# A change to a kernel

A Trainium2 kernel in Tile. Each change is traced through the code before it is run; then its result is given, and at the end why.

## The inputs

From the reference program:

~~~python
D_MODEL = 1024
BATCH = 1
SEQ = 2048
DEPTH = 1
PLE_DIM = 256
EXPAND = 2
D_MIX = EXPAND * D_MODEL
GLA_WIDTH = D_MIX // 2
GLA_HEADS = 4
GLA_KEY_WIDTH = GLA_WIDTH // 2
GLA_HEAD_K = GLA_KEY_WIDTH // GLA_HEADS
GLA_HEAD_V = GLA_WIDTH // GLA_HEADS
GLA_GATE_RANK = 16
GLA_GATE_NORMALIZER = 16.0
GLA_CHUNK = 64
SSD_WIDTH = D_MIX - GLA_WIDTH
SSD_HEAD_DIM = 64
SSD_HEADS = SSD_WIDTH // SSD_HEAD_DIM
SSD_GROUPS = 2
SSD_HEADS_PER_GROUP = SSD_HEADS // SSD_GROUPS
SSD_STATE = 128
SSD_CONV = 4
SSD_CHUNK = 64
SSD_CONV_DIM = SSD_WIDTH + 2 * SSD_GROUPS * SSD_STATE
EPS = 1e-6
SPLIT_SIZES = (GLA_KEY_WIDTH, GLA_KEY_WIDTH, GLA_WIDTH, GLA_WIDTH, GLA_GATE_RANK, SSD_WIDTH, SSD_CONV_DIM, SSD_HEADS)
D_IN_PROJ = sum(SPLIT_SIZES)
kernel_name = 'hymba_gla_ssd_hybrid_block'
_first_inputs = setup_inputs
_narrow_inputs = setup_inputs
~~~

The reference program's inputs, by name, type and shape:

~~~text
x: float32 [1, 2048, 1024]
p: float32 [1, 1, 2048, 256]
norm_w: float32 [1, 1024]
w_in: float32 [1, 1024, 5664]
gla_gate_up: float32 [1, 16, 512]
gla_gate_b: float32 [1, 512]
gla_norm_w: float32 [1, 256]
conv_w: float32 [1, 4, 1536]
conv_b: float32 [1, 1536]
dt_bias: float32 [1, 16]
a_log: float32 [1, 16]
d_skip: float32 [1, 16]
ssd_norm_w: float32 [1, 1024]
w_out: float32 [1, 2048, 1024]
w_pe: float32 [1, 256, 1024]
w_pe_gate: float32 [1, 1024, 1024]
pe_norm_w: float32 [1, 1024]
final_norm_w: float32 [1024]
~~~

## The kernel

This version passes the check below.

~~~python
from contextlib import ExitStack
import concourse.bass as bass
from concourse import mybir
from concourse._compat import with_exitstack
F32 = mybir.dt.float32
F32R = mybir.dt.float32r
BF16 = mybir.dt.bfloat16
I32 = mybir.dt.int32
AF = mybir.ActivationFunctionType
ALU = mybir.AluOpType
PSUM = bass.MemoryType.PSUM
DRAM = bass.MemoryType.DRAM
P = 128
D = 1024
KT = D // P
TB = 512
NT = TB // P
EPS = 1e-6
GH = 4
SCALE_K = P ** -0.5
C_NW, C_PW, C_FW, C_SW, C_GW, C_D, C_CW, C_CB, C_DTB, C_AL = 0, 8, 16, 24, 32, 34, 42, 90, 102, 118
C_N = 134
M_ID, M_TRI, M_ONE, M_N = 0, 128, 256, 384
SB = {"tmp": 6, "wraw": 2, "whi": 4, "wlo": 4, "rb": 1, "urb": 1, "v": 2, "bc": 2, "sg": 1, "qm": 2, "km": 2, "kn": 1, "st": 2,
      "bt": 1, "ctl": 1, "xs": 1, "cb": 1, "bn": 1, "xd": 2, "xe": 1, "ec": 1, "em": 4, "sq": 1, "lrT": 1}
T_B, T_C, T_XS, T_Z, T_Q, T_K = 0, 2, 4, 12, 20, 24
@with_exitstack
def hybrid_kernel(ctx, tc, x_nat, x_t, p_t, w_t, w_n0, w_n, w_o, w_g, w_p, prm, gup, cst, out):
    nc = tc.nc
    mm = nc.tensor.matmul
    act = nc.scalar.activation
    tt = nc.vector.tensor_tensor
    stt = nc.vector.scalar_tensor_tensor
    NB = x_t.shape[0]
    const = ctx.enter_context(tc.tile_pool(name="const", bufs=1))
    state = ctx.enter_context(tc.tile_pool(name="state", bufs=1))
    big = ctx.enter_context(tc.tile_pool(name="big", bufs=1))
    wp = ctx.enter_context(tc.tile_pool(name="wp", bufs=2))
    sb = ctx.enter_context(tc.tile_pool(name="sb", bufs=2))
    sm = ctx.enter_context(tc.tile_pool(name="sm", bufs=2))
    psd = ctx.enter_context(tc.tile_pool(name="psd", bufs=4, space=PSUM))
    pss = ctx.enter_context(tc.tile_pool(name="pss", bufs=4, space=PSUM))
    dr = ctx.enter_context(tc.tile_pool(name="dr", bufs=2, space=DRAM))
    cf = const.tile([P, M_N], F32, name="cf")
    pr = const.tile([P, C_N], F32, name="pr")
    nc.sync.dma_start(out=pr, in_=prm)
    ht0 = big.tile([P, KT, TB], F32, name="ht", tag="ht")
    for k in range(4):
        nc.sync.dma_start(out=ht0[:, k, :], in_=x_t[0, :, k, :])
    ident = cf[:, M_ID:M_ID + P]
    tri = cf[:, M_TRI:M_TRI + P]
    ones = cf[:, M_ONE:M_ONE + P]
    rst = const.tile([P, TB], BF16, name="rst")
    nc.vector.memset(rst, 1.0)
    nc.vector.memset(rst.rearrange("p (a b) -> p a b", b=P)[:, :, 0:1], 0.0)
    rst = const.tile([P, TB], BF16, name="rst")
    maski = const.tile([P, P], I32, name="maski")
    eps1 = const.tile([P, 1], F32, name="eps1")
    nc.vector.memset(eps1, EPS)
    eps4 = const.tile([P, 1], F32, name="eps4")
    nc.vector.memset(eps4, 4.0 * EPS)
    aneg = const.tile([P, 16], F32, name="aneg")
    act(out=aneg[:, 0:1], in_=eps1, func=AF.Ln)
    hcw = const.tile([P, 60], F32, name="hcw")
    hgw = const.tile([P, 2], F32, name="hgw")
    gst = const.tile([P, 512], F32R, name="gst")
    def late_consts():
        nc.gpsimd.memset(rst, 1.0)
        nc.gpsimd.memset(rst.rearrange("p (a b) -> p a b", b=P)[:, :, 0:1], 0.0)
        nc.vector.tensor_copy(out=maski, in_=tri)
        nc.vector.tensor_scalar_mul(out=hcw, in0=pr[:, C_CW:C_CW + 60], scalar1=0.5)
        nc.vector.tensor_scalar_mul(out=hgw, in0=pr[:, C_GW:C_GW + 2], scalar1=0.5)
        graw = sb.tile([P, 512], F32, name="graw", tag="tmp", bufs=SB["tmp"])
        nc.sync.dma_start(out=graw, in_=gup)
        nc.scalar.copy(out=gst, in_=graw)
        for r in (32, 96):
            tt(out=gst[r:r + 32], in0=graw[r:r + 32], in1=gst[r:r + 32].bitcast(F32), op=ALU.subtract)
    def first_loads():
        for k in range(4, KT):
            nc.sync.dma_start(out=ht0[:, k, :], in_=x_t[0, :, k, :])
        nc.sync.dma_start(out=cf, in_=cst)
    lrn = state.tile([P, NT, 4, 32], F32, name="lrn")
    nc.gpsimd.memset(lrn, 0.0)
    nc.gpsimd.memset(lrn[:, :, 0:2, 16:17], 1.0)
    am = state.tile([P, NT, P], F32, name="am")
    nc.gpsimd.memset(am, 0.0)
    halo = state.tile([P, 12, 3], F32, name="halo")
    nc.gpsimd.memset(halo, 0.0)
    gT = []
    for h in range(GH):
        t = state.tile([P, 256], F32, name=f"gT{h}")
        nc.gpsimd.memset(t, 0.0)
        gT.append(t)
    sS = []
    for g in range(2):
        t = state.tile([P, 512], F32, name=f"sS{g}")
        nc.gpsimd.memset(t, 0.0)
        sS.append(t)
    gD = []
    for h in range(GH):
        t = sm.tile([P, NT + 1], F32, name="gD", tag=f"gD{h}", bufs=2)
        nc.gpsimd.memset(t, 0.0)
        gD.append(t)
    LAST_TAGS = {KT - 4: ("qm", "km", "qm", "km"), KT - 3: ("em", "em", "em", "em")}
    plan = []
    for b in range(NB):
        def natural(src):
            plan.extend((src[i], 1152 if src is w_n0 else 1024, None) for i in range(2))
        def tseq(lst, tags=None):
            plan.extend((s, 1024, tags) for s in lst)
        def oseq(q):
            plan.extend((w_o[q, i], 1024, None) for i in range(4))
        natural(w_n0)
        tseq([w_t[T_B], w_t[T_C]] + [w_t[T_XS + i] for i in range(2)])
        natural(w_n[0])
        tseq([w_t[T_XS + i] for i in range(2, 4)])
        tseq([w_t[T_Q], w_t[T_K]])
        natural(w_n[1])
        tseq([w_t[T_Z + i] for i in range(4)])
        natural(w_n[2])
        tseq([w_t[T_Q + 1], w_t[T_K + 1]])
        tseq([w_t[T_B + 1], w_t[T_C + 1]])
        oseq(2)
        tseq([w_t[T_XS + 4 + i] for i in range(2)])
        natural(w_n[3])
        tseq([w_t[T_XS + 4 + i] for i in range(2, 4)])
        natural(w_n[4])
        tseq([w_t[T_Q + 2], w_t[T_K + 2]])
        oseq(0)
        natural(w_n[5])
        natural(w_n[6])
        tseq([w_t[T_Q + 3], w_t[T_K + 3]])
        tseq([w_t[T_Z + 4 + i] for i in range(4)])
        oseq(1)
        oseq(3)
        for i in range(8):
            if i % 4 == 0:
                tseq([w_p[i // 4]])
            tseq([w_g[i]], LAST_TAGS.get(i) if b == NB - 1 else None)
    ready = []
    cursor = [0]
    def prep_w():
        if cursor[0] == len(plan):
            return
        src, n, tags = plan[cursor[0]]
        cursor[0] += 1
        raw = wp.tile([P, n], F32, name="wraw", tag="wraw", bufs=SB["wraw"])
        nc.sync.dma_start(out=raw, in_=src)
        res = []
        hn = n // 2
        for i in range(2):
            pool, th, tl = (sb, tags[2 * i], tags[2 * i + 1]) if tags else (wp, "whi", "wlo")
            hi = pool.tile([P, hn], F32R, name="whi", tag=th, bufs=SB[th])
            lo = pool.tile([P, hn], F32R, name="wlo", tag=tl, bufs=SB[tl])
            s = raw[:, i * hn:(i + 1) * hn]
            nc.scalar.copy(out=hi, in_=s)
            tt(out=lo, in0=s, in1=hi.bitcast(F32), op=ALU.subtract)
            res.append((hi, lo))
        ready.append(res)
    def take_w():
        while len(ready) < 2 and cursor[0] < len(plan):
            prep_w()
        return ready.pop(0)
    side = []
    def step():
        for g in list(side):
            try:
                next(g)
            except StopIteration:
                side.remove(g)
    def drain(g):
        while g in side:
            step()
    def dense_t(rhi, rlo, n=TB, wt=None):
        ps = psd.tile([P, TB], F32, name="psd")[:, 0:n]
        wt = wt or take_w()
        for i in range(2):
            hi, lo = wt[i]
            for kk in range(4):
                k = 4 * i + kk
                sl = slice(kk * P, (kk + 1) * P)
                mm(out=ps, lhsT=hi[:, sl], rhs=rhi(k), start=(k == 0), stop=False)
                mm(out=ps, lhsT=hi[:, sl], rhs=rlo(k), start=False, stop=False)
                mm(out=ps, lhsT=lo[:, sl], rhs=rhi(k), start=False, stop=(k == KT - 1))
        return ps
    def dense_n(n, ug):
        per = 2 if n == 256 else 1
        banks = [psd.tile([P, TB], F32, name="psd") for _ in range(NT // per)]
        outs = [banks[t // per][:, (t % per) * n:(t % per + 1) * n] for t in range(NT)]
        for i in range(2):
            wt = take_w()
            for t in range(NT):
                for kk in range(4):
                    k = 4 * i + kk
                    hi, lo = wt[kk // 2]
                    sl = slice((kk % 2) * n, (kk % 2 + 1) * n)
                    ts = slice(t * P, (t + 1) * P)
                    first = k == 0 and t % per == 0
                    last = k == KT - 1
                    mm(out=outs[t], lhsT=ug(0, k)[:, ts], rhs=hi[:, sl], start=first, stop=False,
                       skip_group_check=True)
                    mm(out=outs[t], lhsT=ug(0, k)[:, ts], rhs=lo[:, sl], start=False, stop=False,
                       skip_group_check=True)
                    mm(out=outs[t], lhsT=ug(1, k)[:, ts], rhs=hi[:, sl], start=False, stop=last,
                       skip_group_check=True)
            if i == 0:
                step()
        return banks, outs
    def rsqrt_tiny(s, n, scale, eps):
        ms = sm.tile([P, n], F32, name="ms", tag="ms")
        nc.vector.tensor_scalar(out=ms, in0=s, scalar1=scale, scalar2=eps, op0=ALU.mult, op1=ALU.add)
        y = sm.tile([P, n], F32, name="yy", tag="yy")
        sh = sm.tile([P, n], I32, name="sh", tag="sh")
        nc.vector.tensor_scalar(out=sh, in0=ms.bitcast(I32), scalar1=1, scalar2=None,
                                op0=ALU.logical_shift_right)
        nc.vector.tensor_scalar(out=y.bitcast(I32), in0=sh, scalar1=-1, scalar2=0x5F3759DF,
                                op0=ALU.mult, op1=ALU.add)
        q = sm.tile([P, n], F32, name="qq", tag="qq")
        for _ in range(3):
            tt(out=q, in0=y, in1=y, op=ALU.mult)
            stt(out=q, in0=q, scalar=-0.5, in1=ms, op0=ALU.mult, op1=ALU.mult)
            stt(out=y, in0=q, scalar=1.5, in1=y, op0=ALU.add, op1=ALU.mult)
        return y
    def rstd_ln(ps, scale, eps_ap, n=TB, tag="rb"):
        ms = sb.tile([P, n], F32, name="rms", tag="tmp", bufs=SB["tmp"])
        act(out=ms, in_=ps, func=AF.Identity, scale=scale, bias=eps_ap)
        y = sb.tile([P, n], F32, name="rbc", tag=tag, bufs=SB[tag])
        act(out=y, in_=ms, func=AF.Ln)
        act(out=y, in_=y, func=AF.Exp, scale=-0.5)
        q = sb.tile([P, n], F32, name="rq", tag="tmp", bufs=SB["tmp"])
        act(out=q, in_=y, func=AF.Square)
        stt(out=q, in0=q, scalar=-0.5, in1=ms, op0=ALU.mult, op1=ALU.mult)
        stt(out=y, in0=q, scalar=1.5, in1=y, op0=ALU.add, op1=ALU.mult)
        return y
    def sum_bc(*parts, n=TB):
        ps = pss.tile([P, TB], F32, name="pss")[:, 0:n]
        for i, a in enumerate(parts):
            mm(out=ps, lhsT=ones, rhs=a, start=(i == 0), stop=(i == len(parts) - 1))
        return ps
    class SumSq:
        def __init__(self, eng=None):
            self.acc = None
            self.eng = eng or nc.gpsimd
        def add(self, src, cs=slice(0, TB), last=False):
            if self.acc is None:
                self.acc = sb.tile([P, TB], F32, name="sq0", tag="sq", bufs=SB["sq"])
                act(out=self.acc, in_=src, func=AF.Square)
                return
            sq = sb.tile([P, cs.stop - cs.start], F32, name="sqt", tag="tmp", bufs=SB["tmp"])
            act(out=sq, in_=src, func=AF.Square)
            if last:
                return (self.acc[:, cs], sq)
            self.eng.tensor_tensor(out=self.acc[:, cs], in0=self.acc[:, cs], in1=sq, op=ALU.add)
    def u_scale_steps(b, res):
        ss = sm.tile([P, NT], F32, name="uss", tag="uss")
        for t in range(NT):
            xn = wp.tile([P, D], F32, name="xn", tag="wraw", bufs=SB["wraw"])
            nc.sync.dma_start(out=xn, in_=x_nat[b * TB + t * P:b * TB + (t + 1) * P, :])
            act(out=xn, in_=xn, func=AF.Square, accum_out=ss[:, t:t + 1])
            if t % 2:
                yield
        rs = rsqrt_tiny(ss, NT, 1.0 / D, EPS)
        dg = sb.tile([P, NT, P], F32, name="dg", tag="tmp", bufs=SB["tmp"])
        for t in range(NT):
            nc.vector.tensor_scalar_mul(out=dg[:, t, :], in0=ident, scalar1=rs[:, t:t + 1])
        yield
        ps = sum_bc(dg.rearrange("p a b -> p (a b)"))
        rb = sb.tile([P, TB], F32, name="urb", tag="urb", bufs=SB["urb"])
        nc.scalar.copy(out=rb, in_=ps)
        res.append(rb)
    def u_steps(b, rb, res, src=None):
        u = big.tile([P, 2, KT, TB], F32R, name="u", tag="u")
        res.append(u)
        for k in range(KT):
            xp = sb.tile([P, TB], F32, name="xp", tag="tmp", bufs=SB["tmp"])
            if src is None:
                nc.sync.dma_start(out=xp, in_=x_t[b, :, k, :])
            stt(out=xp, in0=xp if src is None else src[:, k, :], scalar=pr[:, C_NW + k:C_NW + k + 1], in1=rb, op0=ALU.mult, op1=ALU.mult)
            nc.scalar.copy(out=u[:, 0, k, :], in_=xp)
            eng = nc.gpsimd if src is None or k % 2 else nc.vector
            eng.tensor_tensor(out=u[:, 1, k, :], in0=xp, in1=u[:, 0, k, :].bitcast(F32), op=ALU.subtract)
            yield
    def conv_silu(ps, cc, dst):
        acc = sb.tile([P, TB], F32, name="acc", tag="tmp", bufs=SB["tmp"])
        w = lambda j: hcw[:, cc * 4 + j:cc * 4 + j + 1]
        act(out=acc, in_=ps, func=AF.Identity, scale=w(3), bias=hcw[:, 48 + cc:49 + cc])
        for j in (2, 1, 0):
            s = 3 - j
            stt(out=acc[:, s:TB], in0=ps[:, 0:TB - s], scalar=w(j), in1=acc[:, s:TB],
                op0=ALU.mult, op1=ALU.add)
            stt(out=acc[:, 0:s], in0=halo[:, cc, j:3], scalar=w(j), in1=acc[:, 0:s],
                op0=ALU.mult, op1=ALU.add)
        nc.vector.tensor_copy(out=halo[:, cc, :], in_=ps[:, TB - 3:TB])
        th = sb.tile([P, TB], F32, name="th", tag="tmp", bufs=SB["tmp"])
        act(out=th, in_=acc, func=AF.Tanh)
        stt(out=dst, in0=th, scalar=1.0, in1=acc, op0=ALU.add, op1=ALU.mult)
    def lr_steps(lrT, dtr, cx):
        lps = pss.tile([P, TB], F32, name="pss")
        for t in range(NT):
            nc.tensor.transpose(out=lps[:, t * P:(t + 1) * P], in_=lrn[:, t].rearrange("p a b -> p (a b)"),
                                identity=ident)
        nc.scalar.copy(out=lrT, in_=lps)
        tt(out=lrT[64:128], in0=lps[64:128], in1=lrT[64:128].bitcast(F32), op=ALU.subtract)
        NS = NT * 16
        flat = lambda a: a.rearrange("p a b -> p (a b)")
        dtf = flat(dtr)
        wk = sb.tile([P, 5, NS], F32, name="wk", tag="tmp", bufs=SB["tmp"])
        e, r, s1, s2, po = (wk[:, i, :] for i in range(5))
        act(out=e, in_=dtf, func=AF.Abs)
        act(out=e, in_=e, func=AF.Exp, scale=-1.0)
        nc.vector.tensor_scalar_add(out=r, in0=e, scalar1=2.0)
        nc.vector.reciprocal(out=r, in_=r)
        tt(out=s1, in0=e, in1=r, op=ALU.mult)
        tt(out=s2, in0=s1, in1=s1, op=ALU.mult)
        nc.vector.tensor_scalar_mul(out=po, in0=s2, scalar1=2.0 / 17)
        for c in (15, 13, 11, 9, 7, 5, 3):
            stt(out=po, in0=po, scalar=2.0 / c, in1=s2, op0=ALU.add, op1=ALU.mult)
        stt(out=po, in0=po, scalar=2.0, in1=s1, op0=ALU.add, op1=ALU.mult)
        dt = sm.tile([P, NT, 16], F32, name="dt", tag="dt", bufs=1)
        stt(out=flat(dt), in0=dtf, scalar=0.0, in1=po, op0=ALU.max, op1=ALU.add)
        dta = sm.tile([P, NT, 16], F32, name="dta", tag="dta", bufs=1)
        tt(out=dta, in0=dt, in1=aneg.unsqueeze(1).broadcast_to([P, NT, 16]), op=ALU.mult)
        yield
        yield
        yield
        cps = pss.tile([P, TB], F32, name="pss")
        mm(out=cps[:, 0:NS], lhsT=tri, rhs=flat(dta), start=True, stop=True)
        mm(out=cps[:, NS:2 * NS], lhsT=ones, rhs=flat(dta), start=True, stop=True)
        tps = pss.tile([P, TB], F32, name="pss")
        for t in range(NT):
            mm(out=tps[0:16, t * P:(t + 1) * P], lhsT=dta[:, t, :], rhs=tri, start=True, stop=True)
        ct = sb.tile([P, TB], F32, name="ct", tag="tmp", bufs=SB["tmp"])
        nc.vector.tensor_copy(out=ct[0:16], in_=tps[0:16])
        ect = sb.tile([P, TB], F32, name="ect", tag="tmp", bufs=SB["tmp"])
        act(out=ect[0:16], in_=tps[0:16], func=AF.Exp)
        cd = dr.tile([NT, 16, P], F32, name="cd")
        nc.gpsimd.dma_start(out=cd.rearrange("t h i -> h t i"), in_=ct[0:16].rearrange("h (t i) -> h t i", i=P))
        ecd = dr.tile([NT, 16, P], F32, name="ecd")
        nc.gpsimd.dma_start(out=ecd.rearrange("t h i -> h t i"), in_=ect[0:16].rearrange("h (t i) -> h t i", i=P))
        cum = sm.tile([P, NT, 16], F32, name="cum", tag="cum", bufs=1)
        nc.vector.tensor_copy(out=flat(cum), in_=cps[:, 0:NS])
        elast = sm.tile([P, NT, 16], F32, name="elast", tag="elast", bufs=1)
        act(out=flat(elast), in_=cps[:, NS:2 * NS], func=AF.Exp)
        dte = sm.tile([P, NT, 16], F32, name="dte", tag="dte", bufs=1)
        tt(out=flat(dte), in0=cps[:, NS:2 * NS], in1=flat(cum), op=ALU.subtract)
        act(out=flat(dte), in_=flat(dte), func=AF.Exp)
        cx.update(dt=dt, cum=cum, elast=elast, dte=dte, cd=cd, ecd=ecd)
    def loga_steps(lrT, heads, bcs):
        for h in heads:
            gps = pss.tile([P, TB], F32, name="pss")
            mm(out=gps, lhsT=gst[:, h * P:(h + 1) * P], rhs=lrT, start=True, stop=True)
            e = sb.tile([P, TB], F32, name="ge", tag="tmp", bufs=SB["tmp"])
            act(out=e, in_=gps, func=AF.Abs)
            act(out=e, in_=e, func=AF.Exp, scale=-1.0)
            act(out=e, in_=e, func=AF.Ln, bias=1.0)
            stt(out=e, in0=gps, scalar=0.0, in1=e, op0=ALU.min, op1=ALU.subtract)
            bc = sb.tile([P, NT, P], F32, name="bc", tag="bc", bufs=SB["bc"])
            nc.vector.tensor_tensor_scan(out=bc.rearrange("p a b -> p (a b)"), data0=rst, data1=e,
                                         initial=0.0, op0=ALU.mult, op1=ALU.add)
            bcs[h] = bc
        yield
    def gla_decay(h, bc):
        b63 = sm.tile([P, NT], F32, name="b63", tag="b63")
        nc.vector.tensor_copy(out=b63, in_=bc[:, :, 63])
        gd = sm.tile([P, NT + 1], F32, name="gD", tag=f"gD{h}", bufs=2)
        nc.vector.tensor_copy(out=gd[:, 0:1], in_=gD[h][:, NT:NT + 1])
        tt(out=gd[:, 1:NT + 1], in0=bc[:, :, P - 1], in1=b63, op=ALU.subtract)
        gD[h] = gd
        fs = sm.tile([P, NT], F32, name="fs", tag="fs")
        tt(out=fs, in0=gd[:, 0:NT], in1=b63, op=ALU.add)
        act(out=fs, in_=fs, func=AF.Exp, scale=1.0 / 16)
        tt(out=bc, in0=bc, in1=b63.unsqueeze(2).broadcast_to([P, NT, P]), op=ALU.subtract)
        qm = sb.tile([P, NT, P], F32, name="qm", tag="qm", bufs=SB["qm"])
        km = sb.tile([P, NT, P], F32, name="km", tag="km", bufs=SB["km"])
        act(out=qm, in_=bc, func=AF.Exp, scale=1.0 / 16)
        act(out=km, in_=bc, func=AF.Exp, scale=-1.0 / 16)
        return fs, qm, km
    def gla_steps(h, v, sg, fs, qm, km, mq):
        sps = pss.tile([P, TB], F32, name="pss")
        tps = pss.tile([P, TB], F32, name="pss")
        for t in range(NT):
            mm(out=sps[:, t * P:(t + 1) * P], lhsT=km[:, t, :], rhs=qm[:, t, :], start=True, stop=True)
        nc.vector.copy_predicated(out=am, mask=maski.unsqueeze(1).broadcast_to([P, NT, P]),
                                  data=sps.rearrange("p (a b) -> p a b", b=P))
        for t in range(NT):
            nc.tensor.transpose(out=tps[:, t * P:(t + 1) * P], in_=km[:, t, :], identity=ident)
        kn = sb.tile([P, NT, P], F32, name="kn", tag="kn", bufs=SB["kn"])
        nc.scalar.copy(out=kn.rearrange("p a b -> p (a b)"), in_=tps)
        yield
        ss = sm.tile([P, NT], F32, name="gss", tag="gss")
        rs_in = []
        for i in range(2):
            ops = pss.tile([P, TB], F32, name="pss")
            ups = pss.tile([P, TB], F32, name="pss")
            rs_in.append(ops)
            for j in range(2):
                t = 2 * i + j
                cs = slice(j * 256, (j + 1) * 256)
                mm(out=ups[:, cs], lhsT=kn[:, t, :], rhs=v[:, t, :], start=True, stop=True)
                st = sb.tile([P, 256], F32, name="st", tag="st", bufs=SB["st"])
                act(out=st, in_=gT[h], func=AF.Copy, scale=fs[:, t:t + 1])
                tt(out=gT[h], in0=st, in1=ups[:, cs], op=ALU.add)
                mm(out=ops[:, cs], lhsT=am[:, t, :], rhs=v[:, t, :], start=True, stop=False)
                mm(out=ops[:, cs], lhsT=qm[:, t, :], rhs=st, start=False, stop=True)
                act(out=st, in_=ops[:, cs], func=AF.Square, accum_out=ss[:, t:t + 1])
            if i == 0:
                yield
        rs = rsqrt_tiny(ss, NT, 1.0 / 256, EPS)
        for t in range(NT):
            stt(out=sg[:, t, :], in0=rs_in[t // 2][:, (t % 2) * 256:(t % 2 + 1) * 256],
                scalar=rs[:, t:t + 1], in1=sg[:, t, :], op0=ALU.mult, op1=ALU.mult)
        yield
        for e2 in range(2):
            ps = pss.tile([P, TB], F32, name="pss")
            for t in range(NT):
                nc.tensor.transpose(out=ps[:, t * P:(t + 1) * P], in_=sg[:, t, e2 * P:(e2 + 1) * P],
                                    identity=ident)
            kt = 2 * (h % 2) + e2
            w = hgw[:, e2:e2 + 1]
            act(out=mq[:, 0, kt, :], in_=ps, func=AF.Copy, scale=w)
            stt(out=mq[:, 1, kt, :], in0=ps, scalar=w, in1=mq[:, 0, kt, :].bitcast(F32),
                op0=ALU.mult, op1=ALU.subtract)
            if e2 == 0:
                yield
    def ssd_steps(g, bt, ctl, xs, cx):
        h8 = slice(8 * g, 8 * g + 8)
        S = sS[g]
        S3 = S.rearrange("p (h c) -> p h c", c=64)
        dt, cum, elast, dte, cd, ecd = (cx[n] for n in ("dt", "cum", "elast", "dte", "cd", "ecd"))
        bps = pss.tile([P, TB], F32, name="pss")
        for t in range(NT):
            nc.tensor.transpose(out=bps[:, t * P:(t + 1) * P], in_=bt[:, t, :], identity=ident)
        bn = sb.tile([P, NT, P], F32, name="bn", tag="bn", bufs=SB["bn"])
        nc.scalar.copy(out=bn.rearrange("p a b -> p (a b)"), in_=bps)
        cps = pss.tile([P, TB], F32, name="pss")
        for t in range(NT):
            mm(out=cps[:, t * P:(t + 1) * P], lhsT=bt[:, t, :], rhs=ctl[:, t, :], start=True, stop=True)
        cb = sb.tile([P, NT, P], F32, name="cb", tag="cb", bufs=SB["cb"])
        tt(out=cb, in0=cps.rearrange("p (a b) -> p a b", b=P),
           in1=tri.unsqueeze(1).broadcast_to([P, NT, P]), op=ALU.mult)
        def make_x(t):
            xps = pss.tile([P, TB], F32, name="pss")
            for m in range(4):
                nc.tensor.transpose(out=xps[:, m * P:(m + 1) * P], in_=xs[:, m, t * P:(t + 1) * P], identity=ident)
            xd = sb.tile([P, 8, 64], F32, name="xd", tag="xd", bufs=SB["xd"])
            tt(out=xd, in0=xps.rearrange("p (h c) -> p h c", c=64),
               in1=dt[:, t, h8].unsqueeze(2).broadcast_to([P, 8, 64]), op=ALU.mult)
            xe = sb.tile([P, 8, 64], F32, name="xe", tag="xe", bufs=SB["xe"])
            nc.gpsimd.tensor_tensor(out=xe, in0=xd, in1=dte[:, t, h8].unsqueeze(2).broadcast_to([P, 8, 64]),
                                    op=ALU.mult)
            return xd, xe
        def make_m(t):
            ems = []
            for q in range(2):
                em = sb.tile([P, 4, P], F32, name="em", tag="em", bufs=SB["em"])
                h4 = 8 * g + 4 * q
                nc.sync.dma_start(out=em, in_=cd[t, h4:h4 + 4, :].partition_broadcast(P))
                for hh in range(4):
                    nc.vector.tensor_scalar(out=em[:, hh, :], in0=em[:, hh, :],
                                            scalar1=cum[:, t, h4 + hh:h4 + hh + 1], scalar2=0.0,
                                            op0=ALU.subtract, op1=ALU.min)
                act(out=em, in_=em, func=AF.Exp)
                tt(out=em, in0=em, in1=cb[:, t, :].unsqueeze(1).broadcast_to([P, 4, P]), op=ALU.mult)
                ems.append(em)
            ec = sb.tile([P, 4, P], F32, name="ec", tag="ec", bufs=SB["ec"])
            for hf in range(2):
                src = ecd[t].rearrange("(m two) i -> two m i", two=2)[hf, 4 * g:4 * g + 4, :]
                nc.sync.dma_start(out=ec[64 * hf:64 * hf + 64], in_=src.partition_broadcast(64))
            return ems, ec
        yield
        nx = make_x(0)
        nm = make_m(0)
        yield
        for t in range(NT):
            ts = slice(t * P, (t + 1) * P)
            xd, xe = nx
            ems, ec = nm
            ips = pss.tile([P, TB], F32, name="pss")
            for m in range(4):
                mm(out=ips[:, m * P:(m + 1) * P], lhsT=S[:, m * P:(m + 1) * P], rhs=ctl[:, t, :],
                   start=True, stop=True)
            nps = pss.tile([P, TB], F32, name="pss")
            mm(out=nps, lhsT=bn[:, t, :], rhs=xe.rearrange("p h c -> p (h c)"), start=True, stop=True)
            yps = pss.tile([P, TB], F32, name="pss")
            for m in range(4):
                for z in range(2):
                    mm(out=yps[64 * z:64 * z + 64, m * P:(m + 1) * P], lhsT=xd[:, 2 * m + z, :],
                       rhs=ems[m // 2][:, 2 * (m % 2) + z, :], start=True, stop=True)
            nc.gpsimd.tensor_tensor(out=S3, in0=S3, in1=elast[:, t, h8].unsqueeze(2).broadcast_to([P, 8, 64]),
                                    op=ALU.mult)
            tt(out=S, in0=S, in1=nps, op=ALU.add)
            tt(out=ec, in0=ec, in1=ips.rearrange("p (m i) -> p m i", i=P), op=ALU.mult)
            for m in range(4):
                stt(out=xs[:, m, ts], in0=xs[:, m, ts], scalar=pr[:, C_D + 4 * g + m:C_D + 4 * g + m + 1],
                    in1=yps[:, m * P:(m + 1) * P], op0=ALU.mult, op1=ALU.add)
            tt(out=xs[:, :, ts], in0=xs[:, :, ts], in1=ec, op=ALU.add)
            if t + 1 < NT:
                nx = make_x(t + 1)
                nm = make_m(t + 1)
                yield
    def ssd_norm_steps(g, xs, sqs, mq):
        yield
        ps = sum_bc(sqs.acc)
        y = rstd_ln(ps, 1.0 / 512, eps4)
        for m in range(4):
            stt(out=xs[:, m, :], in0=xs[:, m, :], scalar=pr[:, C_SW + 4 * g + m:C_SW + 4 * g + m + 1],
                in1=y, op0=ALU.mult, op1=ALU.mult)
            nc.scalar.copy(out=mq[:, 0, m, :], in_=xs[:, m, :])
            tt(out=mq[:, 1, m, :], in0=xs[:, m, :], in1=mq[:, 0, m, :].bitcast(F32), op=ALU.subtract)
    def final_steps(b, ht, parts, cs, deng):
        n = cs.stop - cs.start
        yf = rstd_ln(sum_bc(*parts, n=n), 1.0 / D, eps1, n, tag="urb" if b == NB - 1 and cs.start == 0 else "rb")
        yield
        for d in range(KT):
            stt(out=ht[:, d, cs], in0=ht[:, d, cs], scalar=pr[:, C_FW + d:C_FW + d + 1], in1=yf,
                op0=ALU.mult, op1=ALU.mult)
            if d % 2:
                deng.dma_start(out=out[b, :, d - 1:d + 1, cs], in_=ht[:, d - 1:d + 1, cs])
                yield
    def new_mq():
        return big.tile([P, 2, 4, TB], F32R, name="mq", tag="mq", bufs=2)
    ures = []
    rbs = []
    prep_w()
    first_loads()
    um = [new_mq(), new_mq()]
    usq = SumSq(nc.vector)
    def first_split(k):
        w = pr[:, C_NW + k:C_NW + k + 1]
        hi, lo = um[k // 4][:, 0, k % 4, :], um[k // 4][:, 1, k % 4, :]
        act(out=hi, in_=ht0[:, k, :], func=AF.Copy, scale=w)
        stt(out=lo, in0=ht0[:, k, :], scalar=w, in1=hi.bitcast(F32), op0=ALU.mult, op1=ALU.subtract)
    for k in range(4):
        first_split(k)
        usq.add(ht0[:, k, :])
    for k in range(4, KT):
        usq.add(ht0[:, k, :])
    for k in range(4, KT):
        first_split(k)
    late_consts()
    rn = sm.tile([P, NT], F32, name="rn", tag="uss")
    def first_u_steps():
        rb = rstd_ln(sum_bc(usq.acc), 1.0 / D, eps1)
        yield
        tc.keep_in_program_order(act(out=aneg, in_=pr[:, C_AL:C_AL + 16], func=AF.Exp))
        nc.vector.tensor_scalar_mul(out=aneg, in0=aneg, scalar1=-1.0)
        for t in range(NT):
            jk = sb.tile([P, P], F32, name="jk", tag="tmp", bufs=SB["tmp"])
            stt(out=jk, in0=rb[:, t * P:(t + 1) * P], scalar=1.0, in1=ident, op0=ALU.mult, op1=ALU.mult,
                accum_out=rn[:, t:t + 1])
        yield from u_steps(0, rb, ures, ht0)
    pending_final = None
    for b in range(NB):
        if b:
            u = ures.pop(0)
        else:
            gu = first_u_steps()
            side.append(gu)
            step()
        ug = lambda s, k: u[:, s, k, :]
        urhi = lambda k: u[:, 0, k, :]
        urlo = lambda k: u[:, 1, k, :]
        if pending_final is not None:
            side.append(pending_final)
        cx = {}
        bcs = {}
        def dense_v(h):
            n = 256 if h else 288
            if b == 0 and h == 0:
                banks, outs = dense_n(n, lambda s, k: um[k // 4][:, s, k % 4, :])
            else:
                banks, outs = dense_n(n, ug)
            v = sb.tile([P, NT, 256], F32, name="v", tag="v", bufs=SB["v"])
            if h == 0:
                for t in range(NT):
                    if b:
                        nc.scalar.copy(out=v[:, t, :], in_=outs[t][:, 0:256])
                    else:
                        act(out=v[:, t, :], in_=outs[t][:, 0:256], func=AF.Copy, scale=rn[:, t:t + 1])
            else:
                for i in range(2):
                    nc.scalar.copy(out=v[:, 2 * i:2 * i + 2, :], in_=banks[i].rearrange("p (a b) -> p a b", b=256))
            return v, outs
        def g_unit():
            banks, outs = dense_n(256, ug)
            sg = sb.tile([P, NT, 256], F32, name="sg", tag="sg", bufs=SB["sg"])
            for i in range(2):
                sl = sg[:, 2 * i:2 * i + 2, :].rearrange("p a b -> p (a b)")
                act(out=sl, in_=banks[i], func=AF.Tanh, scale=0.5)
                stt(out=sl, in0=sl, scalar=1.0, in1=banks[i], op0=ALU.add, op1=ALU.mult)
            return sg
        def gla_units(h, v, mq, sg=None):
            if sg is None:
                sg = g_unit()
                step()
            fs, qm, km = gla_decay(h, bcs[h])
            qf = qm.rearrange("p a b -> p (a b)")
            kf = km.rearrange("p a b -> p (a b)")
            ps = dense_t(urhi, urlo)
            stt(out=qf, in0=ps, scalar=SCALE_K, in1=qf, op0=ALU.mult, op1=ALU.mult)
            step()
            ps = dense_t(urhi, urlo)
            tt(out=kf, in0=ps, in1=kf, op=ALU.mult)
            step()
            gen = gla_steps(h, v, sg, fs, qm, km, mq)
            side.append(gen)
            return gen
        def ssd_units(g, before, between):
            ps = dense_t(urhi, urlo)
            bt = sb.tile([P, NT, P], F32, name="bt", tag="bt", bufs=SB["bt"])
            conv_silu(ps, 8 + g, bt.rearrange("p a b -> p (a b)"))
            step()
            ps = dense_t(urhi, urlo)
            ctl = sb.tile([P, NT, P], F32, name="ctl", tag="ctl", bufs=SB["ctl"])
            conv_silu(ps, 10 + g, ctl.rearrange("p a b -> p (a b)"))
            step()
            before()
            xs = sb.tile([P, 4, TB], F32, name="xs", tag="xs", bufs=SB["xs"])
            for m in range(4):
                ps = dense_t(urhi, urlo)
                conv_silu(ps, 4 * g + m, xs[:, m, :])
                step()
                if m == 1:
                    mid = between()
            gen = ssd_steps(g, bt, ctl, xs, cx)
            side.append(gen)
            return xs, gen, mid
        def z_units(g, xs, mq):
            sqs = SumSq()
            for m in range(4):
                ps = dense_t(urhi, urlo)
                th = sb.tile([P, TB], F32, name="zth", tag="tmp", bufs=SB["tmp"])
                act(out=th, in_=ps, func=AF.Tanh, scale=0.5)
                stt(out=th, in0=th, scalar=1.0, in1=ps, op0=ALU.add, op1=ALU.mult)
                tt(out=xs[:, m, :], in0=xs[:, m, :], in1=th, op=ALU.mult)
                sqs.add(xs[:, m, :])
                step()
            gen = ssd_norm_steps(g, xs, sqs, mq)
            side.append(gen)
            return gen
        def out_proj(ht, mq, done=None):
            for d2 in range(4):
                wt = take_w()
                for i in range(2):
                    d = 2 * d2 + i
                    ps = psd.tile([P, TB], F32, name="psd")
                    hi, lo = wt[i]
                    for k in range(4):
                        sl = slice(k * P, (k + 1) * P)
                        mm(out=ps, lhsT=hi[:, sl], rhs=mq[:, 0, k, :], start=(k == 0), stop=False)
                        mm(out=ps, lhsT=hi[:, sl], rhs=mq[:, 1, k, :], start=False, stop=False)
                        mm(out=ps, lhsT=lo[:, sl], rhs=mq[:, 0, k, :], start=False, stop=(k == 3))
                    tt(out=ht[:, d, :], in0=ht[:, d, :], in1=ps, op=ALU.add)
                    if done is not None:
                        done(d)
                step()
        v0, outs = dense_v(0)
        dtr = sm.tile([P, NT, 16], F32, name="dtr", tag="dtr", bufs=1)
        for t in range(NT):
            nc.vector.tensor_scalar_mul(out=lrn[:, t, :, 0:16],
                                        in0=outs[t][:, 256:272].unsqueeze(1).broadcast_to([P, 4, 16]),
                                        scalar1=1.0 if b else rn[:, t:t + 1])
            stt(out=dtr[:, t, :], in0=outs[t][:, 272:288], scalar=1.0 if b else rn[:, t:t + 1],
                in1=pr[:, C_DTB:C_DTB + 16], op0=ALU.mult, op1=ALU.add)
        step()
        if b == 0:
            drain(gu)
            u = ures.pop(0)
        lrT = sb.tile([P, TB], F32R, name="lrT", tag="lrT", bufs=SB["lrT"])
        ps = dense_t(urhi, urlo)
        bt0 = sb.tile([P, NT, P], F32, name="bt", tag="bt", bufs=SB["bt"])
        conv_silu(ps, 8, bt0.rearrange("p a b -> p (a b)"))
        side.append(lr_steps(lrT, dtr, cx))
        step()
        ps = dense_t(urhi, urlo)
        ctl0 = sb.tile([P, NT, P], F32, name="ctl", tag="ctl", bufs=SB["ctl"])
        conv_silu(ps, 10, ctl0.rearrange("p a b -> p (a b)"))
        step()
        xs = sb.tile([P, 4, TB], F32, name="xs", tag="xs", bufs=SB["xs"])
        for m in range(4):
            ps = dense_t(urhi, urlo)
            conv_silu(ps, m, xs[:, m, :])
            if m == 1:
                side.append(loga_steps(lrT, (0, 1), bcs))
            step()
            if m == 1:
                sg0 = g_unit()
                step()
        gs = ssd_steps(0, bt0, ctl0, xs, cx)
        side.append(gs)
        if b:
            ht = big.tile([P, KT, TB], F32, name="ht", tag="ht")
            nc.sync.dma_start(out=ht, in_=x_t[b])
        else:
            ht = ht0
        mqa = new_mq()
        g0 = gla_units(0, v0, mqa, sg0)
        v1, _ = dense_v(1)
        step()
        drain(gs)
        mqc = new_mq()
        gn = z_units(0, xs, mqc)
        g1 = gla_units(1, v1, mqa)
        def mid_v2():
            drain(g1)
            r = dense_v(2)[0]
            step()
            return r
        def mid_c():
            drain(gn)
            out_proj(ht, mqc)
            side.append(loga_steps(lrT, (2, 3), bcs))
        xs, gs, v2 = ssd_units(1, mid_c, mid_v2)
        mqb = new_mq()
        g2 = gla_units(2, v2, mqb)
        out_proj(ht, mqa)
        v3, _ = dense_v(3)
        step()
        g3 = gla_units(3, v3, mqb)
        drain(gs)
        if b + 1 < NB:
            gr = u_scale_steps(b + 1, rbs)
            side.append(gr)
        mqd = new_mq()
        gn = z_units(1, xs, mqd)
        drain(g3)
        if b + 1 < NB:
            drain(gr)
        out_proj(ht, mqb)
        drain(gn)
        if b + 1 < NB:
            gu = u_steps(b + 1, rbs.pop(), ures)
            side.append(gu)
        hw = [None, None]
        hsq = SumSq()
        def h_done(d):
            if d % 4 == 0:
                hw[d // 4] = new_mq()
            hd = ht[:, d, :]
            w = pr[:, C_PW + d:C_PW + d + 1]
            hq = hw[d // 4]
            act(out=hq[:, 0, d % 4, :], in_=hd, func=AF.Copy, scale=w)
            stt(out=hq[:, 1, d % 4, :], in0=hd, scalar=w, in1=hq[:, 0, d % 4, :].bitcast(F32),
                op0=ALU.mult, op1=ALU.subtract)
            hsq.add(hd)
        out_proj(ht, mqd, h_done)
        praw = wp.tile([P, 2 * TB], F32, name="praw", tag="wraw", bufs=SB["wraw"])
        nc.sync.dma_start(out=praw, in_=p_t[b])
        pb = sb.tile([P, 2 * TB], F32R, name="pb", tag="v", bufs=SB["v"])
        nc.scalar.copy(out=pb, in_=praw)
        pl = sb.tile([P, 2 * TB], F32R, name="pl", tag="v", bufs=SB["v"])
        tt(out=pl, in0=praw, in1=pb.bitcast(F32), op=ALU.subtract)
        yh = None
        last = b == NB - 1
        full, h0, h1 = slice(0, TB), slice(0, TB // 2), slice(TB // 2, TB)
        if last:
            jobs = [(d, full) for d in range(KT - 4)] + [(d, hf) for hf in (h0, h1) for d in range(KT - 4, KT)]
        else:
            jobs = [(d, full) for d in range(KT)]
        fsq = SumSq()
        gw = {}
        tails = []
        for d, cs in jobs:
            n = cs.stop - cs.start
            if d % 4 == 0 and cs.start == 0:
                wpe = take_w()
                pp = sb.tile([P, 4, TB], F32, name="pp", tag="xs", bufs=SB["xs"])
                for j in range(4):
                    pps = psd.tile([P, TB], F32, name="psd")
                    for k in range(2):
                        sl = slice(j * P, (j + 1) * P)
                        hi, lo = wpe[k]
                        ks = slice(k * TB, (k + 1) * TB)
                        mm(out=pps, lhsT=hi[:, sl], rhs=pb[:, ks], start=(k == 0), stop=False)
                        mm(out=pps, lhsT=hi[:, sl], rhs=pl[:, ks], start=False, stop=False)
                        mm(out=pps, lhsT=lo[:, sl], rhs=pb[:, ks], start=False, stop=(k == 1))
                    nc.scalar.copy(out=pp[:, j, :], in_=pps)
                if yh is None:
                    yh = rstd_ln(sum_bc(hsq.acc), 1.0 / D, eps1)
                step()
            if d not in gw:
                gw[d] = take_w()
            gps = dense_t(lambda k: hw[k // 4][:, 0, k % 4, cs], lambda k: hw[k // 4][:, 1, k % 4, cs], n, gw[d])
            th = sb.tile([P, n], F32, name="gth", tag="tmp", bufs=SB["tmp"])
            tt(out=th, in0=yh[:, cs], in1=gps, op=ALU.mult)
            act(out=th, in_=th, func=AF.Tanh, scale=0.5)
            if last and (d, cs) == jobs[-1]:
                jk = sm.tile([P, 1], F32, name="jk1", tag="uss")
                tc.keep_in_program_order(act(out=jk, in_=eps1, func=AF.Ln))
            stt(out=th, in0=th, scalar=1.0, in1=pp[:, d % 4, cs], op0=ALU.add, op1=ALU.mult)
            stt(out=ht[:, d, cs], in0=th, scalar=0.5, in1=ht[:, d, cs], op0=ALU.mult, op1=ALU.add)
            parts = fsq.add(ht[:, d, cs], cs, last=(d == KT - 1 and last))
            step()
            if d == KT - 1:
                fin = final_steps(b, ht, parts or (fsq.acc,), cs, nc.sync if last else nc.gpsimd)
                if last:
                    tails.append(fin)
            if last and (d, cs) == jobs[-4]:
                next(tails[0])
        while side:
            step()
        for f in tails:
            for _ in f:
                pass
        pending_final = fin
def pack(x, p, norm_w, w_in, gla_gate_up, gla_gate_b, gla_norm_w, conv_w, conv_b, dt_bias, a_log, d_skip,
         ssd_norm_w, w_out, w_pe, w_pe_gate, pe_norm_w, final_norm_w):
    import numpy as np
    c = np.ascontiguousarray
    x = np.asarray(x)[0]
    p = np.asarray(p)[0, 0]
    w = np.asarray(w_in)[0]
    T = x.shape[0]
    nb = T // TB
    f = np.float32
    def tchunk(m):
        r, n = m.shape
        return m.reshape(r // P, P, n // P, P).transpose(2, 1, 0, 3)
    def nchunk(m):
        n = m.shape[1]
        return m.reshape(2, 4, P, n).transpose(0, 2, 1, 3).reshape(2, P, 4 * n)
    o = {}
    q0, k0, v0, g0, l0, z0, x0, b0, c0, d0 = 0, 512, 1024, 2048, 3072, 3088, 4112, 5136, 5392, 5648
    tcols = [(b0, 256), (c0, 256), (x0, 1024), (z0, 1024), (q0, 512), (k0, 512)]
    o["x_nat"] = c(x)
    o["x_t"] = c(x.T.reshape(KT, P, nb, TB).transpose(2, 1, 0, 3))
    o["p_t"] = c(p.T.reshape(2, P, nb, TB).transpose(2, 1, 0, 3).reshape(nb, P, 2 * TB))
    o["w_t"] = c(np.concatenate([tchunk(w[:, a:a + n]) for a, n in tcols], 0).reshape(28, P, KT * P))
    o["w_n0"] = c(nchunk(np.concatenate([w[:, v0:v0 + 256], w[:, l0:l0 + 16], w[:, d0:d0 + 16]], 1)))
    nat = []
    for h in range(GH):
        if h:
            nat.append(nchunk(w[:, v0 + 256 * h:v0 + 256 * h + 256]))
        nat.append(nchunk(w[:, g0 + 256 * h:g0 + 256 * h + 256]))
    o["w_n"] = c(np.stack(nat))
    wo = np.asarray(w_out)[0].reshape(4, 4, P, 4, 2, P)
    o["w_o"] = c(wo.transpose(0, 3, 2, 4, 1, 5).reshape(4, 4, P, 1024))
    o["w_g"] = c(tchunk(np.asarray(w_pe_gate)[0]).reshape(8, P, KT * P))
    o["w_p"] = c(np.asarray(w_pe)[0].reshape(2, P, 2, 512).transpose(2, 1, 0, 3).reshape(2, P, 1024))
    def cols(a, n):
        return np.asarray(a).reshape(n, P).T
    rows = lambda a: np.broadcast_to(np.asarray(a).reshape(1, 16), (P, 16))
    cw = np.asarray(conv_w)[0].reshape(4, 12, P).transpose(2, 1, 0).reshape(P, 48)
    dsk = np.repeat(np.asarray(d_skip)[0], 64)
    o["prm"] = c(np.concatenate([
        cols(norm_w, 8), cols(pe_norm_w, 8), cols(final_norm_w, 8), cols(ssd_norm_w, 8), cols(gla_norm_w, 2),
        cols(dsk, 8), cw, cols(conv_b, 12), rows(dt_bias), rows(a_log)], 1))
    gs = np.zeros((P, 512), f)
    for r in range(4):
        gs[32 * r:32 * r + 16] = np.asarray(gla_gate_up)[0]
    for r in range(2):
        gs[32 * r + 16] = np.asarray(gla_gate_b)[0]
    o["gup"] = gs
    o["cst"] = c(np.concatenate([np.eye(P, dtype=f), np.triu(np.ones((P, P), f)), np.ones((P, P), f)], 1))
    return o
_ORDER = ["x_nat", "x_t", "p_t", "w_t", "w_n0", "w_n", "w_o", "w_g", "w_p", "prm", "gup", "cst"]
def kernel(**inputs):
    import numpy as np
    import concourse.bacc as bacc
    import concourse.tile as tile
    from concourse.bass_utils import run_bass_kernel_spmd
    packed = pack(**inputs)
    nc = bacc.Bacc("TRN2", target_bir_lowering=False, num_devices=1)
    arrays, args = {}, []
    for name in _ORDER:
        a = packed[name]
        arrays[name] = a
        args.append(nc.dram_tensor(name, a.shape, mybir.dt.from_np(a.dtype), kind="ExternalInput").ap())
    nb = packed["x_t"].shape[0]
    args.append(nc.dram_tensor("out_t", (nb, P, KT, TB), F32, kind="ExternalOutput").ap())
    with tile.TileContext(nc) as tc:
        hybrid_kernel(tc, *args)
    r = run_bass_kernel_spmd(nc, [arrays], core_ids=[0])
    y = np.asarray(r.results[0]["out_t"])
    return np.ascontiguousarray(y.transpose(0, 3, 2, 1).reshape(1, nb * TB, D))
~~~

## The check

Each version is built for the chip and then run in the instruction-level simulator with its race detector on. The run must end, and the outputs must be finite and agree with the reference within bounds. A version can fail by a data race, a semaphore race, a deadlock, NaN or inf, wrong values, a read of memory that it has not written, or a refusal by the build. The simulator fills memory that was never written with NaN and refuses most reads of bytes that still belong to an earlier tile. Tile gives a tile its slot at its first write; tiles of one tag take their slots in the order in which the code first writes them, while other ready work may be reordered; a deadlock over slots is found when the kernel is built. The race detector takes semaphore waits and drains, with what follows from them, as order. Queue order serves between TensorE's matmuls and transposes, except in the row-tile case below; on another engine it does not order a compute instruction's write after an earlier compute instruction's read, whatever the distance. It also counts as data races, when nothing orders them, two engines on one PSUM bank and 32-partition quadrant, reads included; two matmuls from different row tiles of one tiling mode into one bank and quadrant; and two Pool instructions in which different Q7 cores both read or both write the same 16 partitions, the cores being counted from each operand's start partition. A wait on an engine's compute instruction covers its earlier compute instructions. Most reads of SBUF or PSUM bytes last written under another tensor's name are refused, padding included.

## Change 1, to the kernel above

~~~diff
--- before.py
+++ after.py
@@ -50,6 +50,8 @@
     ident = cf[:, M_ID:M_ID + P]
     tri = cf[:, M_TRI:M_TRI + P]
     ones = cf[:, M_ONE:M_ONE + P]
+    ones_r = const.tile([P, P], F32R, name="ones_r")
+    nc.vector.memset(ones_r.bitcast(F32), 1.0)
     rst = const.tile([P, TB], BF16, name="rst")
     nc.vector.memset(rst, 1.0)
     nc.vector.memset(rst.rearrange("p (a b) -> p a b", b=P)[:, :, 0:1], 0.0)
@@ -232,10 +234,17 @@
         stt(out=q, in0=q, scalar=-0.5, in1=ms, op0=ALU.mult, op1=ALU.mult)
         stt(out=y, in0=q, scalar=1.5, in1=y, op0=ALU.add, op1=ALU.mult)
         return y
+    def split(a, n=TB):
+        hi = sb.tile([P, n], F32R, name="shi", tag="tmp", bufs=SB["tmp"])
+        lo = sb.tile([P, n], F32R, name="slo", tag="tmp", bufs=SB["tmp"])
+        nc.scalar.copy(out=hi, in_=a)
+        tt(out=lo, in0=a, in1=hi.bitcast(F32), op=ALU.subtract)
+        return hi, lo
     def sum_bc(*parts, n=TB):
         ps = pss.tile([P, TB], F32, name="pss")[:, 0:n]
-        for i, a in enumerate(parts):
-            mm(out=ps, lhsT=ones, rhs=a, start=(i == 0), stop=(i == len(parts) - 1))
+        lst = [x for a in parts for x in split(a, n)]
+        for i, a in enumerate(lst):
+            mm(out=ps, lhsT=ones_r, rhs=a, start=(i == 0), stop=(i == len(lst) - 1))
         return ps
     class SumSq:
         def __init__(self, eng=None):
~~~

### Trace

1. Hunks, in order.
   - Hunk 1 adds `ones_r`, a [128, 128] F32R tile in `const` (bufs=1), filled by a VectorE memset through `.bitcast(F32)`.
   - Hunk 2a adds `split(a, n)`: two F32R tiles of tag `tmp` (6 slots), one ScalarE copy and one VectorE subtract.
   - Hunk 2b changes `sum_bc`: each part becomes two rhs operands, `lhsT` becomes `ones_r`, and the PSUM tile still has tag `pss`, cut to `[:, 0:n]`.

2. Space. The margin is small, so the bytes per partition are added, each tile padded to 32.
   - const: cf 1536, pr 544, rst 1024 (one tag, one slot), maski 512, eps1 and eps4 64, aneg 64, hcw 256, hgw 32, gst 2048. Sum 6080.
   - state: lrn 2048, am 2048, halo 160, gT 4096, sS 4096. Sum 12448.
   - big: ht 16384, u 32768, mq 2 x 16384. Sum 81920.
   - wp: wraw 2 x 4608, whi 4 x 2304, wlo 4 x 2304. Sum 27648.
   - sb: tmp 12288, rb 2048, urb 2048, v 8192, bc 4096, sg 4096, qm 4096, km 4096, kn 2048, st 2048, bt 2048, ctl 2048, xs 8192, cb 2048, bn 2048, xd 4096, xe 2048, ec 2048, em 8192, sq 2048, lrT 2048. Sum 81920.
   - sm: gD 256, eight small tags of 64 giving 512, six [P, 64] tiles giving 1536. Sum 2304.
   - The total before is 212320. With 512 for `ones_r` it is 212832. The Trainium skill's SBUF page puts the usable space at about 208 KiB, which is 212992. That leaves almost nothing: it fits, barely.

3. Shapes. For `sum_bc(usq.acc)`, n is 512 and hi and lo are [128, 512]. For `u_scale_steps`, the argument is `dg.rearrange("p a b -> p (a b)")`, 4 x 128 = 512. For the last block, `parts` is `(self.acc[:, cs], sq)`, both 256 wide, and `n = cs.stop - cs.start` is 256. All copies match.

4. Can the slots of `tmp` deadlock? The widest call is the tail.
   - At job (7, h0), `fsq.add(..., last=True)` returns `sq`, which holds one slot. The generator first runs at `next(tails[0])` on `jobs[-4]`, which is (4, h1).
   - Between the two, `gth` and `sqt` of (4, h1) are written. Their readers come earlier in the code than the split, so both can be released.
   - The split then takes hi0, lo0, hi1 and lo1. With `sq` that is five live tiles of six. The matmuls read them next and need no further `tmp` slot.
   - `rms` follows after the matmuls in the code, and a slot is free for it. `rq` likewise.

5. The other holder across a yield is `dg`. It holds one slot, main-line users such as `zth` take at most two more, and the split takes two. Five again at worst. `wk` in `lr_steps` has its last reader before the first yield there. No cycle arises.

6. The tag `sq` has one slot. `hsq.acc` is now read by the ScalarE copy and the VectorE subtract in place of TensorE. `sum_bc(hsq.acc)` is called in job 0 before `fsq.add` writes the next `sq` tile, so the release precedes the need.

7. Is the accumulation group sound? For one part, `lst` has 2 entries: start at i = 0, stop at i = 1. For two parts there are 4: start at 0, stop at 3. All write one `pss` bank over 128 partitions, and no other group is open in that bank. One start clears the bits once, as the PSUM page requires.

8. Values. hi is the rounded part and lo = a - hi, rounded again. 1.0 is exact under any rounding, so hi·1 + lo·1 loses only the residue of lo. The dense products already rest on the same split. `rstd_ln` then consumes a sum that is near fp32. Nothing here can leave the bounds.

9. Races. The copy and subtract use SBUF tiles whose dependencies Tile tracks, and the subtract reads `hi` through a bitcast view of the same tile, as `prep_w` does. GpSimd touches none of it. In `tt(out=lo, in0=a, in1=hi.bitcast(F32))` both inputs start at partition 0, so they share a quadrant.

10. Who writes `ones_r` before its first read? The memset covers all 128 columns on 128 partitions, under the name `ones_r`. No byte stays unwritten.

11. Is `ones_r` legal as an F32R matmul operand? The writers of every other F32R matmul operand are compared.
    - `nc.scalar.copy(out=hi, in_=s)` and `tt(out=lo, ...)` write F32R views.
    - `nc.scalar.copy(out=gst, in_=graw)` and `tt(out=gst[r:r + 32], ...)` do too, as do `lrT`, `u`, `mq`, `pb` and `pl`.
    - In all of these `.bitcast(F32)` stands only on a read. Each producer therefore has F32R as its output dtype and rounds.
    - `nc.vector.memset(ones_r.bitcast(F32), 1.0)` is the only producer whose output dtype is float32 while `mm(out=ps, lhsT=ones_r, ...)` reads float32r.

12. Does that mismatch matter? The DMA page treats float32 to float32r as a cast, so the type stands for rounded data. A build check that an F32R operand comes from an instruction which outputs F32R would look at the writer's dtype and not see that 1.0 is exact. The Trainium skill does not say whether such a check exists. The printed lines show only that this write breaks a pattern kept everywhere else.

13. Weighing. Slots, shapes, values, ordering and PSUM groups all close. Two exposures remain, both at the build: the float32 memset feeding a float32r operand (step 11), and the thin margin (step 2), which fits by the count. The first would be met on every schedule. The forecast is a build refusal over `ones_r`, held with moderate confidence. If the builder accepts that write, the version should pass.

Verdict before the run: the build refuses it (chance of passing: 42 in 100).

### Result

The version passed the check.

## Why change 1 passed

A near version was refused by the build:

~~~text
AssertionError: memset: ap has dtype dt.float32r, which MEMSET cannot write (the compiler back end fails NEFF generation with NCC_IXCG864, an ISA check); memset a float32 bitcast of the access pattern instead, ap.bitcast(dt.float32), which fills it with the constant's float32 bits (a float32r matmul truncates the low 12 mantissa bits of whatever the tile holds)
  line 881, in kernel: hybrid_kernel(tc, *args)
  line 54, in hybrid_kernel: nc.vector.memset(ones_r, 1.0)
~~~

From that version to this one:

~~~diff
--- before.py
+++ after.py
@@ -52,5 +52,5 @@
     ones = cf[:, M_ONE:M_ONE + P]
     ones_r = const.tile([P, P], F32R, name="ones_r")
-    nc.vector.memset(ones_r, 1.0)
+    nc.vector.memset(ones_r.bitcast(F32), 1.0)
     rst = const.tile([P, TB], BF16, name="rst")
     nc.vector.memset(rst, 1.0)
~~~

The change could most easily have broken at the fill of the new constant. `ones_r` is an F32R tile that `mm(out=ps, lhsT=ones_r, ...)` reads on TensorE, and the builder does not let MEMSET write dt.float32r. The near version held `nc.vector.memset(ones_r, 1.0)` and was refused for that; its assertion names this line. This version differs only in `nc.vector.memset(ones_r.bitcast(F32), 1.0)`, the form that the message itself prescribes. The deciding rule comes from the message.

The bytes written are float32 1.0. By the message, a float32r matmul truncates the low 12 mantissa bits, and 1.0 has none set, so the constant stays exact. The data side is kept near fp32 by `split`, whose `lo` is `a - hi`, with both halves summed into one bank.

Space also holds: 212320 bytes per partition before, 212832 with the 512 bytes of `ones_r`, against about 208 KiB, which leaves almost nothing. The six `tmp` slots suffice, since a two-part call holds `sq` plus four split tiles. The simulator pass shows the values within bounds there; a chip run is not run.

The trace in hindsight. Steps 12 and 13 went wrong. Step 11 quoted `nc.vector.memset(ones_r.bitcast(F32), 1.0)` and noticed correctly that every other F32R operand has a producer with F32R output. Step 12 then supposed a build check on the writer's dtype, and step 13 forecast a refusal on it. For this memset, a broken pattern was taken for a broken rule.

The printed code showed that the value needs no rounding: step 8 had already said that 1.0 is exact. It also showed that this memset is the only write made through `.bitcast(F32)`, on a tile declared F32R, which suggests a write made to avoid an output dtype rather than an oversight. That MEMSET refuses float32r is in the message.

The space sum in step 2, the shapes in step 3, the job order in step 4 and the start and stop flags in step 7 recount correctly. Step 9's "GpSimd touches none of it" is too broad: `SumSq` defaults to `nc.gpsimd`, so Pool adds write the accumulators that `split` reads in `sum_bc(hsq.acc)` and `sum_bc(sqs.acc)`; Tile tracks that dependency as well, so the step's conclusion stands.

To carry over. When a constant tile for a float32r matmul is filled by memset, check that the memset writes a float32 bitcast, since MEMSET cannot write float32r, and that the constant has zero low 12 mantissa bits; a float32 memset is not by itself a fault.
